# A change to a kernel

A Trainium2 kernel in raw Bass. Each change is traced through the code before it is run; then its result is given, and at the end why.

## The inputs

From the reference program:

~~~python
D_MODEL = 1024
BATCH = 1
SEQ = 512
DEPTH = 2
PLE_DIM = 256
N_EVEN = (DEPTH + 1) // 2
N_ODD = DEPTH // 2
A_WIDTH = D_MODEL // 2
A_GROUPS = 4
A_GROUP_DIM = A_WIDTH // A_GROUPS
A_CHUNK = 128
B_HEADS = 4
B_HEAD_DIM = (D_MODEL // 2) // B_HEADS
B_WIDTH = B_HEADS * B_HEAD_DIM
B_CONV = 4
B_CHUNK = 64
C_HEADS = 8
C_HEAD_DIM = D_MODEL // (2 * C_HEADS)
C_VALUE_DIM = 2 * C_HEAD_DIM
Q_BLOCK = 128
D_FF = 4 * D_MODEL
EVEN_IN = 2 * A_WIDTH + 4 * B_WIDTH + 2 * B_HEADS
NORM_EPS = 1e-6
RES_SCALE = 0.5
CHUNK = 64
CONV_DIM = D_MODEL // 2
CONV_WIDTH = 3
HG_HEADS = 4
HG_DK = 128
HG_DV = (D_MODEL // 2) // HG_HEADS
HG_FDIM = HG_HEADS * HG_DK
HG_WIDTH = HG_HEADS * HG_DV
SB_HEADS = 16
SB_HEAD_DIM = D_MODEL // SB_HEADS
SB_WIDTH = SB_HEADS * SB_HEAD_DIM
D_FF_2 = 4 * D_MODEL
N_EVEN_2 = (DEPTH + 1) // 2
N_ODD_2 = DEPTH // 2
AB_IN = 3 * CONV_DIM + 2 * HG_FDIM + 2 * HG_WIDTH
AB_MIX = CONV_DIM + HG_WIDTH
EPS = 1e-6
_drawn_inputs = setup_inputs
def setup_inputs(seed=0):
    out = dict(first_inputs(seed))
    for name, value in second_inputs(seed + 1).items():
        if name != "x":
            out[name + "_2"] = value
    return out
def setup_inputs(seed=0):
    import zlib
    import numpy as np
    out = dict(_drawn_inputs(seed))
    spreads = {}
    factors = {'gmlp_v_gain': 3.249,
     'attn_q_gain': 2.854,
     'attn_k_gain': 3.046,
     'ln_ple': 4.688,
     'norm_mix_2': 6.713,
     'norm_mlp_2': 46.01,
     'hg_norm_2': 200.0,
     'lb_logits_2': 8.0,
     'q_norm_2': 200.0,
     'k_norm_2': 200.0,
     'w_qkv_2': 8.0,
     'w_out_c_2': 8.0}
    for name, (base, spread) in spreads.items():
        noise = np.random.default_rng([zlib.crc32(name.encode()), seed]).standard_normal(out[name].shape)
        drawn = base * np.exp(spread * noise) if base else spread * noise
        out[name] = __import__('jax').numpy.asarray(drawn.astype(out[name].dtype))
    for name, factor in factors.items():
        out[name] = (out[name] * factor).astype(out[name].dtype)
    return out
~~~

## The kernel

This version passes the check below. Parts that the changes do not touch are left out, as marked.

~~~python
import math
from contextlib import ExitStack
import concourse.bass as bass
from concourse import mybir
F32 = mybir.dt.float32
F32R = mybir.dt.float32r
I32 = mybir.dt.int32
U32 = mybir.dt.uint32
ALU = mybir.AluOpType
ACT = mybir.ActivationFunctionType
AX_X = mybir.AxisListType.X
P = 128
T = 512
NT = T // P
D = 1024
ND = D // P
# ... lines 17 to 24 left out
        self.sem, self.names, self.n = sem, list(names), 0
# ... lines 26 to 30 left out
    def at(self, unit, name):
        return self.sem, unit * len(self.names) + self.names.index(name) + 1
# ... lines 33 to 35 left out
    rows, at = [], 0
# ... lines 37 to 49 left out
def program(nc: bass.Bass, dram, out, upto="end"):
    rows, col, n_tables = vector_rows()
    ctx = ExitStack()
    with ctx:
        def sb(name, shape, dt=F32):
            return ctx.enter_context(nc.sbuf_tensor(name, shape, dt))
        def sem(name):
            return ctx.enter_context(nc.semaphore(name))
# ... lines 58 to 65 left out
        sq = sb("sq", [P, 2, T])
        rb = sb("rb", [P, 2, T])
        tt = sb("tt", [P, 3, T])
        ident = sb("ident", [P, P])
        ones = sb("ones", [P, P])
# ... lines 71 to 86 left out
        ps = [ctx.enter_context(nc.psum_tensor(f"ps{i}", [P, T], F32)) for i in range(2)]
        pair = [ctx.enter_context(nc.psum_tensor(f"pair{i}", [P, 2, T], F32)) for i in range(3)]
# ... lines 89 to 154 left out
        def take(shape):
            n = int(math.prod(shape))
            a = arena[:, arena_at[0]:arena_at[0] + n]
            arena_at[0] += n
            assert arena_at[0] <= scratch_size, arena_at
            if len(shape) == 2:
                a = a.rearrange("p (a b) -> p a b", b=shape[1])
            if len(shape) == 3:
                a = a.rearrange("p (a b c) -> p a b c", b=shape[1], c=shape[2])
            return a
# ... lines 165 to 363 left out
        def setup_scalar(act):
# ... lines 365 to 369 left out
            nc.scalar.activation(neg_exp_a, gates_b[:, 0:4], ACT.Exp).then_inc(acted, 1)
            act.wait_ge(for_act, 1)
            nc.scalar.activation(small[:, 40:42], small[:, 38:40], ACT.Exp).then_inc(acted, 1)
            act.wait_ge(for_act, 2)
            nc.scalar.activation(small[:, 56:68], small[:, 44:56], ACT.Exp).then_inc(acted, 1)
# ... lines 375 to 400 left out
        def ada_product(v, layer, quarter, m):
            part, k = divmod(m, ND)
            acc, w = ada_acc[:, part, :], ada_w[:, m % 4, :]
# ... lines 404 to 412 left out
            if k == ND - 1:
                v.wait_ge(ada_read, 16 * quarter + (4 + 48 * layer + m + 1))
                nc.vector.tensor_copy(small[:, 36:37], ones[:, 0:1]).then_inc(ada_summed, 1)
        def ada_finish(v, layer):
            v.wait_ge(ada_turned, 6 * layer + 8)
            at = 48 * layer
            nc.vector.tensor_tensor(mod[:, at:at + 48], ps[6][:, 0:48], vt[:, col["ada_b_2"] + at:col["ada_b_2"] + at + 48],
                                    ALU.add).then_inc(mod_ready, 1)
# ... lines 421 to 425 left out
        def setup_vector(v):
# ... lines 427 to 436 left out
            nc.vector.tensor_copy(small[:, 33:34], ones[:, 0:1]).then_inc(consts_ready, 1)
# ... lines 438 to 463 left out
            nc.vector.tensor_copy(small[:, 34:35], ones[:, 0:1]).then_inc(for_act, 1)
# ... lines 465 to 469 left out
            nc.vector.tensor_copy(small[:, 35:36], ones[:, 0:1]).then_inc(for_act, 1)
# ... lines 471 to 474 left out
            link(nc.vector.tensor_tensor(small[:, 68:72], small[:, 56:60], small[:, 60:64], ALU.add))
            link(nc.vector.tensor_tensor(small[:, 68:72], small[:, 68:72], small[:, 64:68], ALU.add))
            link(nc.vector.reciprocal(small[:, 72:76], small[:, 68:72]))
            link(nc.vector.tensor_tensor(lb, small[:, 56:60], small[:, 72:76], ALU.mult))
            link(nc.vector.tensor_scalar(one_minus_lb, lb, -1.0, 1.0, ALU.mult, ALU.add))
# ... lines 480 to 485 left out
        norm_pe = Steps(sem("norm_pe"), ["sum"])
        norm_act = Steps(sem("norm_act"), [f"sq{k}" for k in range(ND)] + ["ln", "rstd"])
# ... lines 488 to 494 stand in the diff
        def normed(i):
# ... lines 496 to 509 stand in the diff
        def raw_low(v, i, k):
            if i in RAW_INTO:
                hi, lo = RAW_INTO[i]
                v.wait_ge(raw_hi, ND * (i - 1) + k + 1)
                nc.vector.scalar_tensor_tensor(out=lo[:, k, :], in0=h[:, k, :], scalar=norm_gain(i, k)[0],
                                               in1=hi[:, k, :].bitcast(F32), op0=ALU.mult, op1=ALU.subtract
                                               ).then_inc(raw_lo, 1)
        def norm_add(v, i, k):
# ... lines 518 to 531 stand in the diff
                              ("ln_mix_o", 0), ("ln_mlp", 8), ("ln_ple", 8)][i]
                c = col[name] + base + k
                return vt[:, c:c + 1], 0.0
            n = i - 6
            s = 24 * n + k
            return mod_gain[:, 8 * n + k:8 * n + k + 1], mod[:, s:s + 1]
# ... lines 538 to 543 stand in the diff
            nc.tensor.matmul(norm_bank(i)[:, :], ones[:, :], sq[:, 0, :], start=False, stop=True).then_inc(*norm_pe("sum"))
        def norm_root(act, i):
            act.wait_ge(*norm_pe.at(i, "sum"))
            nc.scalar.activation(rb[:, 1, :], norm_bank(i)[:, :], ACT.Ln, scale=1.0 / D, bias=eps_col
                                 ).then_inc(*norm_act("ln"))
            act.wait_ge(*norm_act.at(i, "ln"))
            nc.scalar.activation(rs[:, :], rb[:, 1, :], ACT.Exp, scale=-0.5).then_inc(*norm_act("rstd"))
# ... lines 551 to 575 left out
        def norm_vector(v, i):
# ... lines 577 to 579 left out
            v.wait_ge(*norm_act.at(i, "rstd"))
# ... lines 581 to 589 left out
        def add_chunk(v, q, j, n, gate, wide=False):
            v.wait_ge(*done(q, j))
            bank = ps[j] if wide else ps[j % 2]
            nc.vector.scalar_tensor_tensor(out=h[:, n, :], in0=bank[:, :], scalar=gate, in1=h[:, n, :],
                                           op0=ALU.mult, op1=ALU.add).then_inc(bank_free[j], 1)
# ... lines 595 to 602 left out
        def half_part(pe, name, half, n, places, mixed=None):
# ... lines 604 to 656 left out
        mlp_act = Steps(sem("mlp_act"), sum(([f"square{n}", f"hi{n}"] for n in range(8)), []))
# ... lines 658 to 686 left out
        def mlp_scalar(act, i, norm_before, next_norm):
            mid_hi, _ = mlp_tiles(i)[1]
            if norm_before in RAW_INTO:
                norm_root(act, norm_before)
            for u, q, quarter in mlp_quarters(act, i):
# ... lines 692 to 697 left out
                for n in range(8):
# ... lines 699 to 701 left out
                    nc.scalar.activation(tt[:, n % 3, :], relu[:, n % 2, :], ACT.Square).then_inc(*mlp_act(f"square{n}"))
# ... lines 703 to 711 left out
        def mlp_vector(v, i, layer2, norm_before, next_norm):
            mid_hi, mid_lo = mlp_tiles(i)[1]
            if norm_before in RAW_INTO:
                v.wait_ge(*norm_act.at(norm_before, "rstd"))
            if i == 0:
                for slot in range(4):
                    nc.vector.tensor_copy(small[:, 35:36], ones[:, 0:1]).then_inc(ada_read, 1)
                    v.wait_ge(ada_read, slot + 1)
                for slot in range(2):
                    nc.vector.tensor_copy(small[:, 35:36], ones[:, 0:1]).then_inc(ada_turned, 1)
                    v.wait_ge(ada_turned, slot + 1)
            for u, q, quarter in mlp_quarters(v, i):
                def beside(n):
                    if with_ada(i, quarter):
                        for m in ada_pieces_at(n):
                            ada_product(v, i, quarter, m)
# ... lines 728 to 757 left out
        ple_pe = Steps(sem("ple_pe"), ["p0", "p1"] + [f"proj{n}" for n in range(8)])
        ple_act = Steps(sem("ple_act"), ["p0", "p1"])
        ple_dve = Steps(sem("ple_dve"), [f"mul{n}" for n in range(8)] + ["add"])
# ... lines 761 to 763 left out
        def ple_tensor(pe, i, norm_before):
# ... lines 765 to 773 left out
            for n in range(8):
# ... lines 775 to 778 left out
                if n < 2:
                    pe.wait_ge(*ple_act.at(i, "p1"))
# ... lines 781 to 802 left out
        def ple_vector(v, i, norm_before, next_norm):
# ... lines 804 to 810 left out
            v.wait_ge(*norm_act.at(norm_before, "rstd"))
            logits(0)
            for n in range(8):
# ... lines 814 to 822 left out
                nc.vector.tensor_tensor(h[:, n, :], h[:, n, :], tt[:, n % 3, :], ALU.add).then_inc(ple_add, 1)
                if n >= 2:
                    norm_add(v, next_norm, n - 1)
                if n >= 1:
                    raw_low(v, next_norm, n - 1)
            raw_low(v, next_norm, 7)
        ple_open = sem("ple_open")
        ple_dve.names.remove("add")
        ple_add = sem("ple_add")
        def rsqrt(act, steps, unit, name, src, dst, tmp, scale):
            nc.scalar.activation(tmp, src, ACT.Ln, scale=scale, bias=eps_col).then_inc(*steps(f"{name}_ln"))
            act.wait_ge(*steps.at(unit, f"{name}_ln"))
            nc.scalar.activation(dst, tmp, ACT.Exp, scale=-0.5).then_inc(*steps(f"{name}_rs"))
# ... lines 836 to 839 left out
        gmlp_act = Steps(sem("gmlp_act"), ["sq", "v_ln", "v_rs", "nat", "hi"])
# ... lines 841 to 845 left out
        def gmlp_tensor(pe):
# ... lines 847 to 855 left out
            for g in range(4):
                gm_v = gm_vs[:, g % 2, :]
                pe.wait_ge(*freed(*gmlp_chunks(g)[1]))
                nc.tensor.matmul(ps[2][:, :], ones[:, :], gm_v, start=True, stop=True).then_inc(*gmlp_pe("mean"))
                front(g + 1, 0)
                pe.wait_ge(*gmlp_act.at(g, "sq"))
                nc.tensor.matmul(ps[3][:, :], ones[:, :], sq[:, 0, :], start=True, stop=True).then_inc(*gmlp_pe("var"))
# ... lines 863 to 874 left out
        def gmlp_scalar(act):
# ... lines 876 to 884 left out
            for g in range(4):
                act.wait_ge(*gmlp_dve.at(g, "xc"))
                nc.scalar.activation(sq[:, 0, :], gm_xc, ACT.Square).then_inc(*gmlp_act("sq"))
# ... lines 888 to 895 left out
        def gmlp_vector(v):
            for g in range(4):
# ... lines 898 to 900 left out
                nc.vector.scalar_tensor_tensor(out=gm_xc, in0=ps[2][:, :], scalar=-1.0 / P, in1=gm_v, op0=ALU.mult,
                                               op1=ALU.add).then_inc(*gmlp_dve("xc"))
                v.wait_ge(*gmlp_dve.at(g, "xc"))
                v.wait_ge(*gmlp_act.at(g, "v_rs"))
                nc.vector.tensor_tensor(gm_xc, gm_xc, rb[:, 0, :], ALU.mult).then_inc(*gmlp_dve("vn"))
                c = col["gmlp_v_gain"] + g
                v.wait_ge(*gmlp_pe.at(g, "mix"))
                nc.vector.scalar_tensor_tensor(out=blocks(gm_s), in0=blocks(ps[5][:, :]), scalar=vt[:, c:c + 1],
                                               in1=over_blocks(gmlp_bs[:, g, :]), op0=ALU.mult,
                                               op1=ALU.add).then_inc(*gmlp_dve("s"))
# ... lines 911 to 933 left out
        def gates_scalar(act):
# ... lines 935 to 943 left out
            nc.scalar.activation(ga_e, ga_e, ACT.Exp, scale=-1.0).then_inc(*gates_act("exp"))
            act.wait_ge(*gates_act.at(0, "exp"))
            nc.scalar.activation(ga_e, ga_e, ACT.Ln, bias=1.0).then_inc(*gates_act("ln"))
        def gates_first(v):
            v.wait_ge(*gates_pe.at(0, "turn"))
            logits = ps[5][:, 0:32].rearrange("p (b e) -> p b e", e=8)
            nc.vector.tensor_tensor(ga_x, logits[:, :, 4:8], gates_b[:, 4:8].unsqueeze(1).to_broadcast([P, NT, 4]),
                                    ALU.add).then_inc(*gates_dve("x"))
            nc.vector.tensor_copy(small[:, 37:38], ones[:, 0:1]).then_inc(*gates_dve("copy"))
        def gates_rest(v):
            v.wait_ge(*gates_act.at(0, "ln"))
            nc.vector.scalar_tensor_tensor(out=ga_x, in0=ga_x, scalar=0.0, in1=ga_e, op0=ALU.max,
                                           op1=ALU.add).then_inc(*gates_dve("sp"))
# ... lines 957 to 973 left out
        decay = dl_cols[:, 36:40]
# ... lines 975 to 986 left out
        delta_act = Steps(sem("delta_act"), ["kb", "kd", "vb"]
                          + sum(([f"y{l - 1}"] * (l > 1) + [f"p{l}"] for l in range(1, LEVELS)), []) + ["z", "y6", "w", "u"])
        delta_dve = Steps(sem("delta_dve"), ["decay", "x_i", "y_i", "at", "am1", "pt", "x", "y", "q_dec"]
# ... lines 990 to 1000 left out
        def delta_tensor(pe):
# ... lines 1002 to 1010 left out
            def k_sum(u):
# ... lines 1012 to 1014 left out
                nc.tensor.matmul(ps[6][:, :], ones[:, :], sq[:, 1, :], start=True, stop=True).then_inc(*dfront_pe("k_sum"))
            def q_sum(u):
# ... lines 1017 to 1019 left out
                nc.tensor.matmul(ps[7][:, :], ones[:, :], sq[:, 0, :], start=True, stop=True).then_inc(*dfront_pe("q_sum"))
            def o_sum(u):
                pe.wait_ge(*delta_out_act.at(u, "o_sq"))
                nc.tensor.matmul(ps[3][:, :], ones[:, :], dl_w, start=True, stop=True).then_inc(delta_o_sum, 1)
# ... lines 1024 to 1031 left out
            for u in range(4):
                def beside(place):
                    first, n = BESIDE.get(place, (0, 0))
                    for d in range(first, first + n, 2):
                        if u < 3:
                            dense(pe, quads["delta"] + u + 1, d // 8, x_hi, x_lo, ks=range(d % 8, d % 8 + 2))
                        else:
                            half_part(pe, "out_e", 0, d // 4, range(d % 4, d % 4 + 2), lambda k: gmlp_dve.at(k, "lo"))
# ... lines 1040 to 1060 left out
                beside("s0")
# ... lines 1062 to 1065 left out
                beside("s1")
                pe.wait_ge(*delta_act.at(u, "vb"))
                for l in range(1, LEVELS):
                    n = 2 ** l
                    pe.wait_ge(*delta_dve.at(u, f"am{l}"))
                    pe.wait_ge(*delta_dve.at(u, "x" if l == 1 else f"xm{l - 1}"))
# ... lines 1072 to 1080 stand in the diff
                    halved(4, dl_y, lambda b: packed(dl_p[:, b * 64:(b + 1) * 64], n), n, f"x{l}")
                    beside(f"b{l}")
                pe.wait_ge(*delta_dve.at(u, "xm6"))
                turned(5, dl_x, "turn6")
                beside("w")
# ... lines 1086 to 1105 left out
        def delta_scalar(act):
            def decays_first(u):
                act.wait_ge(*dfront_pe.at(u, "rows_g"))
                nc.scalar.activation(dl_eg, ps[2][:, :], ACT.Exp).then_inc(*dfront_act("eg"))
                act.wait_ge(*dfront_dve.at(u, "gc_col"))
                nc.scalar.activation(egcol, gccol, ACT.Exp).then_inc(*dfront_act("egc"))
            def decays_rest(u):
                act.wait_ge(*dfront_dve.at(u, "dt_arg"))
                nc.scalar.activation(dl_dt, dl_dt, ACT.Exp).then_inc(*dfront_act("dt"))
                act.wait_ge(*dfront_dve.at(u, "kd_arg"))
                nc.scalar.activation(kdcol, kdcol, ACT.Exp).then_inc(*dfront_act("kd_col"))
# ... lines 1117 to 1120 left out
            def squared(u, x):
                buf, c = {"q": (dl_q, 0), "k": (dl_k, 1)}[x]
                act.wait_ge(*dfront_act.at(u, f"{x}_s"))
                nc.scalar.activation(sq[:, c, :], buf, ACT.Square).then_inc(*dfront_act(f"{x}_sq"))
# ... lines 1125 to 1136 left out
            def o_high(u):
                act.wait_ge(*delta_out_dve.at(u, "o_g"))
                nc.scalar.activation(m_hi[:, 4 + u, :], tt[:, 0, :], ACT.Copy).then_inc(*delta_out_act("o_hi"))
# ... lines 1140 to 1150 left out
            for u in range(4):
# ... lines 1152 to 1161 left out
                scaled(dl_kb, ps[6], becol, "kb")
# ... lines 1163 to 1167 left out
                    o_root(u - 1)
                for l in range(1, LEVELS):
# ... lines 1170 to 1182 stand in the diff
                    if l == 6:
                        if u < 3:
# ... lines 1185 to 1202 left out
                nc.scalar.activation(dl_w, dl_o, ACT.Square).then_inc(*delta_out_act("o_sq"))
            o_root(3)
            o_high(3)
        def delta_vector(v):
# ... lines 1207 to 1258 left out
            def k_normal(u):
                v.wait_ge(*dfront_act.at(u, "k_rs"))
                nc.vector.tensor_tensor(dl_k, dl_k, rb[:, 1, :], ALU.mult).then_inc(*dfront_dve("k_n"))
# ... lines 1262 to 1288 left out
            for u in range(4):
# ... lines 1290 to 1295 left out
                nc.vector.tensor_copy(decay, blocks(dl_eg)[:, :, P - 1:P].rearrange("p b o -> p (b o)")
                                      ).then_inc(*delta_dve("decay"))
                nc.vector.tensor_copy(blocks(dl_x), over_blocks(ident[:, :])).then_inc(*delta_dve("x_i"))
                nc.vector.tensor_copy(blocks(dl_y), over_blocks(ident[:, :])).then_inc(*delta_dve("y_i"))
                v.wait_ge(*delta_pe.at(u, "kk"))
                front_own(u, "dtb")
                nc.vector.tensor_tensor(dl_at, ps[4][:, :], dl_dtb, ALU.mult).then_inc(*delta_dve("at"))
# ... lines 1303 to 1321 left out
                for l in range(1, LEVELS):
# ... lines 1323 to 1328 left out
                    nc.vector.tensor_tensor(left(dl_x, n), left(dl_x, n), packed(ps[4][:, 0:T // 2], n), ALU.add
                                            ).then_inc(*delta_dve(f"xm{l}"))
# ... lines 1331 to 1339 stand in the diff
                        if l == 5:
# ... lines 1341 to 1377 left out
        class Front:
            def __init__(self, name, out, q, k, v, nat):
                self.out, self.raw = out, name == "attn"
                self.quad, self.q, self.k, self.v, self.nat = name, q, k, v, nat
                self.q_summed, self.k_summed, self.v_turned = (sem(f"{name}_{x}") for x in ("q_sum", "k_sum", "v_turn"))
                self.q_rooted = Steps(sem(f"{name}_q_root"), ["sq", "q_ln", "q_rs"])
                self.k_rooted = Steps(sem(f"{name}_k_root"), ["sq", "k_ln", "k_rs"])
                self.v_nat, self.q_n, self.k_n = (sem(f"{name}_{x}") for x in ("v_nat", "q_n", "k_n"))
# ... lines 1386 to 1419 left out
            def q_sum(self, pe, w, bank):
                if w >= 8:
                    return
                pe.wait_ge(*self.q_rooted.at(w, "sq"))
# ... lines 1424 to 1427 left out
                nc.tensor.matmul(bank[:, :], ones64[:, :], sq[:, 0, :], start=True, stop=True).then_inc(self.q_summed, 1)
            def k_sum(self, pe, w, bank, bank_read=None):
                if w >= 8:
                    return
                pe.wait_ge(*self.k_rooted.at(w, "sq"))
# ... lines 1433 to 1436 left out
                nc.tensor.matmul(bank[:, :], ones64[:, :], sq[:, 1, :], start=True, stop=True).then_inc(self.k_summed, 1)
# ... lines 1438 to 1458 left out
            def squared(self, act, x, w):
# ... lines 1460 to 1465 left out
                nc.scalar.activation(sq[:, c, :], buf, ACT.Square).then_inc(*root("sq"))
# ... lines 1467 to 1479 left out
            def q_normal(self, v, w, gain):
                v.wait_ge(*self.q_rooted.at(w, "q_rs"))
                nc.vector.scalar_tensor_tensor(out=self.q[w % 2], in0=self.q[w % 2], scalar=gain, in1=rb[:, 0, :],
                                               op0=ALU.mult, op1=ALU.mult).then_inc(self.q_n, 1)
            def k_normal(self, v, w, gain):
                v.wait_ge(*self.k_rooted.at(w, "k_rs"))
                nc.vector.scalar_tensor_tensor(out=self.k[w % 2], in0=self.k[w % 2], scalar=gain, in1=rb[:, 1, :],
                                               op0=ALU.mult, op1=ALU.mult).then_inc(self.k_n, 1)
        N_ITEMS = 8 * NT
        def item(g):
# ... lines 1490 to 1509 stand in the diff
        def at_col(g, what):
            c = 8 * (g % 4) + 2 * ("max", "sum", "inv", "lam").index(what)
            return at_small[:, c:c + 2]
        def at_bank(u):
            return ps[1] if u < 7 else ps[7]
        def attn_constants():
            for c in range(NT):
                last = nc.vector.tensor_scalar(at_bias[:, c * P:(c + 1) * P], idx[:, :], -1.0, float(384 - c * P),
                                               ALU.mult, ALU.add)
            last.then_inc(bias_made, 1)
            nc.vector.wait_ge(bias_made, 1)
            nc.vector.tensor_scalar(at_o, at_bias, 0.0, BIG, ALU.is_lt, ALU.mult).then_inc(bias_made, 1)
            nc.vector.wait_ge(bias_made, 2)
            nc.vector.tensor_tensor(at_bias, at_bias, at_o, ALU.add).then_inc(bias_made, 1)
            nc.vector.wait_ge(bias_made, 3)
            nc.vector.tensor_scalar(at_dist, at_bias, -1.0, None, ALU.mult).then_inc(bias_made, 1)
        def attn_tensor(pe):
            f = at_front
            def scores(g):
                if g >= N_ITEMS:
                    return
                u, i, b, n = item(g)
# ... lines 1532 to 1546 stand in the diff
                pe.wait_ge(f.v_nat, u + 1)
                if u + 2 < 8:
                    pe.wait_ge(*f.q_rooted.at(u + 2, "q_ln"))
                for kb in range(NT):
                    last = nc.tensor.matmul(at_bank(u)[:, kb * P:T], at_nat[:, kb * P:(kb + 1) * P], at_w[:, kb, kb * P:T],
                                            start=(kb == 0), stop=(kb == NT - 1), skip_group_check=True)
                last.then_inc(at_pv, 1)
            def o_sum(u, bank):
                pe.wait_ge(*at_mix.at(u, "o_sq"))
                nc.tensor.matmul(bank[:, :], ones[:, :], at_sq, start=True, stop=True).then_inc(at_o_summed, 1)
# ... lines 1557 to 1565 left out
            for g in range(N_ITEMS):
                u, i, b, n = item(g)
                f.parts(pe, u, i, 0)
# ... lines 1569 to 1575 stand in the diff
                f.parts(pe, u, i, 1)
                if i == 3:
# ... lines 1578 to 1586 left out
        def attn_scalar(act):
            f = at_front
            def exps(g):
                if g >= N_ITEMS:
                    return
# ... lines 1592 to 1598 stand in the diff
                act.wait_ge(at_pv, u + 1)
                nc.scalar.activation(at_o, at_bank(u)[:, :], ACT.Copy).then_inc(*at_mix("o_raw"))
                act.wait_ge(*at_mix.at(u, "o_raw"))
                nc.scalar.activation(at_sq, at_o, ACT.Square).then_inc(*at_mix("o_sq"))
# ... lines 1603 to 1605 left out
            def o_high(u):
                act.wait_ge(at_o_t, u + 1)
                nc.scalar.activation(m_hi[:, u, :], tt[:, 0, :], ACT.Copy).then_inc(at_o_hi, 1)
# ... lines 1609 to 1625 left out
            for g in range(N_ITEMS):
# ... lines 1627 to 1639 left out
                act.wait_ge(at_turn, g + 1)
                nc.scalar.activation(at_w[:, 0:b + 1, b * P:(b + 1) * P],
                                     pair[g % 3][:, 0, 0:n].rearrange("p (k t) -> p k t", t=P), ACT.Copy).then_inc(at_kept, 1)
# ... lines 1643 to 1647 left out
                if (u, i) == (6, 1):
                    f.taken(act, "v", 7, sq[:, 0, :])
# ... lines 1650 to 1652 left out
            o_root(7, ps[6])
            o_high(7)
# ... lines 1655 to 1671 stand in the diff
                                               op1=ALU.mult).then_inc(at_o_t, 1)
            def rest(u):
# ... lines 1674 to 1680 stand in the diff
            full_low(v, 3, 0, at_w)
            f.rooted(v, "q", 0)
# ... lines 1683 to 1692 left out
            full_low(v, 3, 7, at_w)
            maxima(0)
# ... lines 1695 to 1701 stand in the diff
                nc.vector.tensor_scalar(at_col(g, "lam"), at_col(g, "inv"), neg_lam, None, ALU.mult).then_inc(*at_share("lam"))
                nc.vector.tensor_scalar(p0, p0, at_col(g, "inv")[:, 0:1], None, ALU.mult).then_inc(*at_share("p0"))
                v.wait_ge(*at_share.at(g, "p0"))
                nc.vector.scalar_tensor_tensor(out=p0, in0=p1, scalar=at_col(g, "lam")[:, 1:2], in1=p0, op0=ALU.mult,
                                               op1=ALU.add).then_inc(*at_share("diff"))
                for n_out in out_ends(u, i, 0):
                    add_half(v, "out_o", 0, n_out, 1.0)
                if g == 0:
                    f.rooted(v, "k", 1)
# ... lines 1711 to 1717 stand in the diff
                    f.k_normal(v, u + 1, k_gain)
                if i == 2 and u:
# ... lines 1720 to 1725 left out
        st_q, st_k = [take([T]) for _ in range(2)], [take([T]) for _ in range(2)]
        st_v, st_nat = take([T]), take([T])
        st_log = [take([2, T]) for _ in range(3)]
# ... lines 1729 to 1734 left out
        st_item = Steps(sem("st_item"), ["sp", "sum", "lb", "lw"])
# ... lines 1736 to 1738 left out
        def stick_tensor(pe):
            f = st_front
# ... lines 1741 to 1747 stand in the diff
                if g >= 3:
                    pe.wait_ge(st_kept, g - 2)
                for r in range(2):
                    half = slice(64 * r, 64 * r + 64)
                    nc.tensor.matmul(pair[g % 3][:, r, 0:n], st_q[u % 2][half, b * P:(b + 1) * P],
                                     st_k[u % 2][half, 0:n], start=True, stop=False)
                for r in range(2):
                    last = nc.tensor.matmul(pair[g % 3][:, r, n - P:n], ident_r[:, :], barred[:, :], start=False, stop=True)
                last.then_inc(st_z, 1)
            def values(u):
# ... lines 1758 to 1761 left out
                for kb in range(NT):
                    for r in range(2):
                        last = nc.tensor.matmul(pv_bank(u)[64 * r:64 * r + 64, kb * P:T],
                                                st_nat[:, kb * P + 64 * r:kb * P + 64 * r + 64],
                                                st_w[:, r, kb, kb * P:T], start=(kb == 0), stop=(kb == NT - 1),
# ... lines 1767 to 1773 left out
            for g in range(3):
                scores(g)
# ... lines 1776 to 1782 stand in the diff
                    for kb in range(b + 1):
                        last = nc.tensor.transpose(pair[g % 3][:, r, kb * P:(kb + 1) * P],
                                                   st_log[g % 3][:, r, kb * P:(kb + 1) * P], ident[:, :])
# ... lines 1786 to 1796 left out
        def stick_scalar(act):
            f = st_front
# ... lines 1799 to 1805 stand in the diff
                act.wait_ge(*st_soft.at(g, "abs"))
                nc.scalar.activation(buf, buf, ACT.Exp, scale=-1.0).then_inc(*st_soft("exp"))
# ... lines 1808 to 1818 left out
            soft(1)
# ... lines 1820 to 1826 stand in the diff
                if i == 0 and u:
# ... lines 1828 to 1837 left out
                nc.scalar.activation(st_w[:, :, 0:b + 1, b * P:(b + 1) * P],
                                     pair[g % 3][:, :, 0:n].rearrange("p r (k t) -> p r k t", t=P), ACT.Copy
# ... lines 1840 to 1842 left out
                if (u, i) == (6, 1):
                    f.taken(act, "v", 7, sq[:, 0, :])
# ... lines 1845 to 1847 left out
        def stick_vector(v):
# ... lines 1849 to 1853 left out
                                        ).then_inc(st_lo, 1)
# ... lines 1855 to 1861 stand in the diff
                nc.vector.scalar_tensor_tensor(out=sp, in0=z, scalar=0.0, in1=buf, op0=ALU.max, op1=ALU.add
                                               ).then_inc(*st_item("sp"))
                v.wait_ge(*st_item.at(g, "sp"))
                for r in range(2):
                    back = st_sp[:, r, 0:n][:, ::-1]
                    last = nc.vector.tensor_tensor_scan(st_sum[:, r, 0:n][:, ::-1], back, back, 0.0, ALU.add, ALU.max)
                last.then_inc(*st_item("sum"))
                for n_out in out_ends(*divmod(g - 1, NT), 1):
# ... lines 1870 to 1919 left out
        def hgrn_tensor(pe):
# ... lines 1921 to 1936 left out
            def o_sum(u):
                pe.wait_ge(*hout_act.at(u, "o_sq"))
                nc.tensor.matmul(ps[6][:, :], ones[:, :], sq[:, 0, :], start=True, stop=True).then_inc(hout_sum, 1)
# ... lines 1940 to 1962 left out
            for u in range(4):
                def beside(l):
                    first, n = HGRN_BESIDE[l]
                    for d in range(first, first + n, 2):
                        if u < 3:
                            x = "fgqv"[d // 8]
                            read = hout_act.at(u - 1, "o_ln") if u else freed(*hgrn_chunk(0, "f"))
                            whole(hgrn_chunk(u + 1, x), range(d % 8, d % 8 + 2), (ps[6], read) if x == "q" else None)
                        else:
                            half_part(pe, "out_ab", 0, d // 4, range(d % 4, d % 4 + 2), lambda k: conv_dve.at(k, "lo"))
# ... lines 1973 to 2011 left out
        def hgrn_scalar(act):
# ... lines 2013 to 2040 left out
            def decay(u, l):
                steps = hgrn_act if l else hfront_act
                e = hg_es[:, (LEVELS * u + l) % 2, :]
                act.wait_ge(*d_made(u, l))
                nc.scalar.activation(e, e, ACT.Abs).then_inc(*steps(f"abs{l}"))
                act.wait_ge(*steps.at(u, f"abs{l}"))
                nc.scalar.activation(e, e, ACT.Exp, scale=-1.0).then_inc(*steps(f"e{l}"))
# ... lines 2048 to 2050 left out
            def o_high(u):
                act.wait_ge(*hout_dve.at(u, "o_g"))
                nc.scalar.activation(m_hi[:, 4 + u, :], tt[:, 0, :], ACT.Copy).then_inc(*hout_act("o_hi"))
# ... lines 2054 to 2063 left out
            for u in range(4):
                decay(u, 1)
                nc.scalar.activation(hg_eb, hg_bs[:, u % 2, :], ACT.Exp).then_inc(*hgrn_act("eb"))
                decay(u, 2)
                act.wait_ge(*hgrn_dve.at(u, "kd_arg"))
                nc.scalar.activation(hg_kd, hg_kd, ACT.Exp).then_inc(*hgrn_act("kd"))
                if u:
                    o_root(u - 1)
                decay(u, 3)
                act.wait_ge(*hgrn_pe.at(u, "v_turn"))
                nc.scalar.activation(hg_vn, ps[7][:, :], ACT.Copy).then_inc(*hgrn_act("vn"))
# ... lines 2075 to 2083 stand in the diff
                    logs(u + 1)
                decay(u, 6)
                if u < 3:
                    plain(u + 1, "q", hg_qs[:, (u + 1) % 2, :])
                    decay(u + 1, 0)
# ... lines 2089 to 2092 left out
                nc.scalar.activation(sq[:, 0, :], hg_o, ACT.Square).then_inc(*hout_act("o_sq"))
            o_root(3)
            o_high(3)
        def hgrn_vector(v):
# ... lines 2097 to 2119 left out
            def forget(u):
                q, j = hgrn_chunk(u, "f")
                v.wait_ge(*freed(q, j))
                nc.vector.tensor_scalar(hg_f, hg_f, one_minus_lb[:, u:u + 1], lb[:, u:u + 1], ALU.mult, ALU.add
                                        ).then_inc(*hfront_dve("f"))
                v.wait_ge(*hfront_dve.at(u, "f"))
                nc.vector.tensor_scalar(hg_ks[:, u % 2, :], hg_f, -1.0, 1.0, ALU.mult, ALU.add).then_inc(*hfront_dve("k"))
# ... lines 2127 to 2188 left out
            for u in range(4):
# ... lines 2190 to 2215 left out
                    gated(u - 1)
                v.wait_ge(*hgrn_act.at(u, "eb"))
# ... lines 2218 to 2228 stand in the diff
                out_part(5)
                joined(u, 6)
# ... lines 2231 to 2239 left out
                for b in (1, 2):
                    s, last_token = slice(b * P, (b + 1) * P), (b + 1) * P - 1
                    v.wait_ge(*hgrn_dve.at(u, f"s{b - 1}"))
                    nc.vector.scalar_tensor_tensor(out=hg_s[:, b, :], in0=hg_s[:, b - 1, :],
                                                   scalar=hg_eb[:, last_token:last_token + 1], in1=ps[7][:, s],
                                                   op0=ALU.mult, op1=ALU.add).then_inc(*hgrn_dve(f"s{b}"))
# ... lines 2246 to 2254 left out
        def project(name, next_norm, mixed, layer2=None):
            return (lambda e: project_tensor(e, name, mixed), lambda e: project_scalar(e, name, next_norm),
                    lambda e: project_vector(e, name, layer2, next_norm))
        def mlp(i, norm_before, next_norm, layer2=None):
# ... lines 2259 to 2323 left out
        def _(sp):
# ... lines 2325 to 2328 left out
        def _(pool):
# ... lines 2330 to 2332 left out
        def _(pe):
# ... lines 2334 to 2340 left out
        def _(act):
# ... lines 2342 to 2348 left out
        def _(v):
# ... lines 2350 to 2375 left out
~~~

## The check

Each version is built for the chip and then run in the instruction-level simulator with its race detector on. The run must end, and the outputs must be finite and agree with the reference within bounds. A version can fail by a data race, a semaphore race, a deadlock, NaN or inf, wrong values, a read of memory that it has not written, or a refusal by the build. The simulator fills memory that was never written with NaN and refuses most reads of bytes that still belong to an earlier tile.

## Change 1, to the kernel above

~~~diff
--- before.py
+++ after.py
@@ -488,7 +488,7 @@
         norm_dve = Steps(sem("norm_dve"), [f"acc{k}" for k in range(1, ND - 1)])
         full_act = Steps(sem("full_act"), [f"hi{k}" for k in range(ND)])
         full_dve = Steps(sem("full_dve"), ["t0", "t1"] + sum(([f"lo{k}", f"t{k + 2}"] for k in range(6)), []) + ["lo6", "lo7"])
-        raw_hi, raw_lo = sem("raw_hi"), sem("raw_lo")
+        raw_hi, raw_lo, raw_sum = sem("raw_hi"), sem("raw_lo"), sem("raw_sum")
         X, M = (x_hi, x_lo), (m_hi, m_lo)
         RAW_INTO = {1: X, 2: X, 3: M, 4: X, 5: X}
         FULL = [0, 3, 6, 7, 8, 9]
@@ -496,14 +496,14 @@
             if i in RAW_INTO:
                 return lambda k: (raw_lo, ND * (i - 1) + k + 1)
             return lambda k: full_dve.at(FULL.index(i), f"lo{k}")
-        def squares(k):
+        def squares(i, k):
             if k == 0:
                 return rb[:, 1, :]
-            return sq[:, 0, :] if k == ND - 1 else ps[5 + 2 * (k % 2)][:, :]
+            return sq[:, 0, :] if k == ND - 1 and i not in RAW_INTO else ps[5 + 2 * (k % 2)][:, :]
         def norm_square(act, i, k):
             if k >= 2:
                 act.wait_ge(*norm_dve.at(i, f"acc{max(k - 2, 1)}"))
-            nc.scalar.activation(squares(k), h[:, k, :], ACT.Square).then_inc(*norm_act(f"sq{k}"))
+            nc.scalar.activation(squares(i, k), h[:, k, :], ACT.Square).then_inc(*norm_act(f"sq{k}"))
             if i in RAW_INTO:
                 nc.scalar.activation(RAW_INTO[i][0][:, k, :], h[:, k, :], ACT.Identity, scale=norm_gain(i, k)[0]
                                      ).then_inc(raw_hi, 1)
@@ -518,14 +518,17 @@
             v.wait_ge(*norm_act.at(i, f"sq{k}"))
             if k >= 2:
                 v.wait_ge(*norm_dve.at(i, f"acc{k - 1}"))
-            nc.vector.tensor_tensor(rb[:, 1, :], rb[:, 1, :], squares(k), ALU.add).then_inc(*norm_dve(f"acc{k}"))
+            nc.vector.tensor_tensor(rb[:, 1, :], rb[:, 1, :], squares(i, k), ALU.add).then_inc(*norm_dve(f"acc{k}"))
         def norm_add_behind(v, i, k):
             if k >= 2:
                 norm_add(v, i, k - 1)
             if k >= 1:
                 raw_low(v, i, k - 1)
-            if k == ND - 1:
+            if k == ND - 1 and i in RAW_INTO:
                 raw_low(v, i, k)
+                v.wait_ge(*norm_act.at(i, "sq7"))
+                v.wait_ge(*norm_dve.at(i, "acc6"))
+                nc.vector.tensor_tensor(rb[:, 1, :], rb[:, 1, :], squares(i, k), ALU.add).then_inc(raw_sum, 1)
         def norm_gain(i, k):
             if i < 6:
                 name, base = [("ln_mix_e", 0), ("ln_mlp", 0), ("ln_ple", 0),
@@ -538,6 +541,10 @@
         def norm_bank(i):
             return ps[4] if i in (1, 4) else ps[2]
         def norm_tensor(pe, i):
+            if i in RAW_INTO:
+                pe.wait_ge(raw_sum, i)
+                nc.tensor.matmul(norm_bank(i)[:, :], ones[:, :], rb[:, 1, :], start=True, stop=True).then_inc(*norm_pe("sum"))
+                return
             pe.wait_ge(*norm_dve.at(i, "acc6"))
             nc.tensor.matmul(norm_bank(i)[:, :], ones[:, :], rb[:, 1, :], start=True, stop=False)
             pe.wait_ge(*norm_act.at(i, "sq7"))
@@ -1072,9 +1079,9 @@
                     if l > 1:
                         turned(5, dl_x, f"turn{l - 1}")
                     halved(7, dl_am, lambda b: left(dl_x[:, b * P:(b + 1) * P], n), n, f"p{l}")
-                    if l == 1 and u < 3:
+                    beside(f"a{l}")
+                    if l == 2 and u < 3:
                         rows(u + 1)
-                    beside(f"a{l}")
                     pe.wait_ge(*delta_act.at(u, f"p{l}"))
                     if l == 1:
                         pe.wait_ge(*delta_dve.at(u, "y"))
@@ -1170,13 +1177,12 @@
                     if l > 1:
                         taken(dl_y, 5, f"y{l - 1}")
                     taken(dl_p, 7, f"p{l}", T // 2)
-                    if l == 1 and u < 3:
+                    if l == 2 and u < 3:
                         decays_first(u + 1)
-                    if l == 3:
-                        if u < 3:
-                            decays_rest(u + 1)
-                        if u:
-                            o_high(u - 1)
+                    if l == 3 and u:
+                        o_high(u - 1)
+                    if l == 4 and u < 3:
+                        decays_rest(u + 1)
                     if l == 5 and u < 3:
                         silu(u + 1, "q")
                         silu(u + 1, "k")
@@ -1331,9 +1337,8 @@
                     if u < 3:
                         if l == 1:
                             conv(u + 1, 0)
-                        if l == 2:
+                        if l == 3:
                             decays(u + 1)
-                        if l == 3:
                             conv(u + 1, 1)
                         if l == 4:
                             conv(u + 1, 2, range(2))
@@ -1490,20 +1495,21 @@
             u, i = divmod(g, NT)
             b = NT - 1 - i
             return u, i, b, (b + 1) * P
+        def rising(g):
+            u, b = divmod(g, NT)
+            return u, b, b, (b + 1) * P
         arena_at[0] = 0
         at_q, at_k = [take([T]) for _ in range(2)], [take([T]) for _ in range(2)]
         at_v, at_nat = take([T]), take([T])
-        at_pr = [take([2, T]) for _ in range(2)]
+        at_pr = [take([2, T]) for _ in range(3)]
         at_w = take([NT, T])
         at_bias, at_o, at_sq, at_rb, at_ln = take([T]), take([T]), take([T]), take([T]), take([T])
-        at_dist = sb("at_dist", [P, T], F32R)[:, :]
-        at_eyes = sb("at_eyes", [P, 2, P], F32R)
-        at_eye = [at_eyes[:, i, :] for i in range(2)]
+        at_dist = sb("at_dist", [P, T])[:, :]
         at_small = take([4 * 8])
         bias_made = sem("bias_made")
         at_front = Front("attn", "out_o", at_q, at_k, at_v, at_nat)
         at_z, at_turn, at_pv, at_o_summed = sem("at_z"), sem("at_turn"), sem("at_pv"), sem("at_o_sum")
-        at_max, at_exp, at_kept, at_eyed = sem("at_max"), sem("at_exp"), sem("at_kept"), sem("at_eyed")
+        at_max, at_exp, at_kept, at_sloped = sem("at_max"), sem("at_exp"), sem("at_kept"), sem("at_sloped")
         at_share = Steps(sem("at_share"), ["inv", "lam", "p0", "diff"])
         at_mix = Steps(sem("at_mix"), ["o_raw", "o_sq", "o_ln", "o_rs"])
         at_o_t, at_o_hi, at_o_lo = sem("at_o_t"), sem("at_o_hi"), sem("at_o_lo")
@@ -1532,15 +1538,12 @@
                 if i == 0:
                     pe.wait_ge(f.q_n, u + 1)
                     pe.wait_ge(f.k_n, u + 1)
-                    pe.wait_ge(at_eyed, u + 1)
                 if g >= 3:
                     pe.wait_ge(at_kept, g - 2)
                 for r in range(2):
                     half = slice(64 * r, 64 * r + 64)
-                    nc.tensor.matmul(pair[g % 3][:, r, 0:n], at_q[u % 2][half, b * P:(b + 1) * P],
-                                     at_k[u % 2][half, 0:n], start=True, stop=False)
-                for r in range(2):
-                    last = nc.tensor.matmul(pair[g % 3][:, r, 0:n], at_eye[u % 2], at_dist[:, T - n:T], start=False, stop=True)
+                    last = nc.tensor.matmul(pair[g % 3][:, r, 0:n], at_q[u % 2][half, b * P:(b + 1) * P],
+                                            at_k[u % 2][half, 0:n], start=True, stop=True)
                 last.then_inc(at_z, 1)
             def values(u):
                 pe.wait_ge(at_kept, NT * u + NT)
@@ -1569,7 +1572,7 @@
                 pe.wait_ge(*at_share.at(g, "diff"))
                 for kb in range(b + 1):
                     last = nc.tensor.transpose(pair[g % 3][:, 0, kb * P:(kb + 1) * P],
-                                               at_pr[g % 2][:, 0, kb * P:(kb + 1) * P], ident[:, :])
+                                               at_pr[g % 3][:, 0, kb * P:(kb + 1) * P], ident[:, :])
                 last.then_inc(at_turn, 1)
                 if i == 0 and u:
                     o_sum(u - 1, ps[1])
@@ -1592,7 +1595,7 @@
                 u, i, b, n = item(g)
                 act.wait_ge(at_max, g + 1)
                 for r in range(2):
-                    nc.scalar.activation(at_pr[g % 2][:, r, 0:n], pair[g % 3][:, r, 0:n], ACT.Exp,
+                    nc.scalar.activation(at_pr[g % 3][:, r, 0:n], at_pr[g % 3][:, r, 0:n], ACT.Exp,
                                          bias=at_col(g, "max")[:, r:r + 1], accum_out=at_col(g, "sum")[:, r:r + 1]
                                          ).then_inc(at_exp, 1)
             def raw(u):
@@ -1655,17 +1658,21 @@
         def attn_vector(v):
             f = at_front
             k_gain = vt[:, col["attn_k_gain"]:col["attn_k_gain"] + 1]
-            def eye(u):
-                if u == 0:
-                    v.wait_ge(bias_made, 4)
-                nc.vector.tensor_scalar(at_eye[u % 2], ident[:, :], 0.5 ** (u + 1), None, ALU.mult).then_inc(at_eyed, 1)
             def maxima(g):
                 if g >= N_ITEMS:
                     return
                 u, i, b, n = item(g)
                 v.wait_ge(at_z, g + 1)
-                nc.vector.tensor_reduce(at_col(g, "max"), pair[g % 3][:, :, 0:n], AX_X, ALU.max, negate=True
-                                        ).then_inc(at_max, 1)
+                if g == 0:
+                    v.wait_ge(bias_made, 4)
+                if g >= 3:
+                    v.wait_ge(at_turn, g - 2)
+                sloped = at_pr[g % 3][:, :, 0:n]
+                nc.vector.scalar_tensor_tensor(out=sloped, in0=at_dist[:, T - n:T].unsqueeze(1).to_broadcast([P, 2, n]),
+                                               scalar=0.5 ** (u + 1), in1=pair[g % 3][:, :, 0:n], op0=ALU.mult,
+                                               op1=ALU.add).then_inc(at_sloped, 1)
+                v.wait_ge(at_sloped, g + 1)
+                nc.vector.tensor_reduce(at_col(g, "max"), sloped, AX_X, ALU.max, negate=True).then_inc(at_max, 1)
             def turned_o(u):
                 v.wait_ge(*at_mix.at(u, "o_rs"))
                 nc.vector.scalar_tensor_tensor(out=tt[:, 0, :], in0=at_o, scalar=sub_gain, in1=at_rb, op0=ALU.mult,
@@ -1674,7 +1681,6 @@
                 v.wait_ge(at_o_hi, u + 1)
                 nc.vector.tensor_tensor(m_lo[:, u, :], tt[:, 0, :], m_hi[:, u, :].bitcast(F32), ALU.subtract
                                         ).then_inc(at_o_lo, 1)
-            eye(0)
             v.wait_ge(*norm_act.at(3, "rstd"))
             full(v, 3, 0, at_w)
             full(v, 3, 1, at_w)
@@ -1695,7 +1701,7 @@
             maxima(1)
             for g in range(N_ITEMS):
                 u, i, b, n = item(g)
-                p0, p1 = at_pr[g % 2][:, 0, 0:n], at_pr[g % 2][:, 1, 0:n]
+                p0, p1 = at_pr[g % 3][:, 0, 0:n], at_pr[g % 3][:, 1, 0:n]
                 v.wait_ge(at_exp, 2 * g + 2)
                 nc.vector.reciprocal(at_col(g, "inv"), at_col(g, "sum")).then_inc(*at_share("inv"))
                 v.wait_ge(*at_share.at(g, "inv"))
@@ -1711,7 +1717,6 @@
                 maxima(g + 2)
                 if i == 0 and u < 7:
                     f.q_normal(v, u + 1, q_gain_o)
-                    eye(u + 1)
                 if i == 1 and u:
                     turned_o(u - 1)
                 if i == 1 and u < 7:
@@ -1741,7 +1746,7 @@
             def scores(g):
                 if g >= N_ITEMS:
                     return
-                u, i, b, n = item(g)
+                u, i, b, n = rising(g)
                 if i == 0:
                     pe.wait_ge(f.q_n, u + 1)
                     pe.wait_ge(f.k_n, u + 1)
@@ -1776,7 +1781,7 @@
             f.part(pe, "k", 1, range(0, 8))
             f.q_sum(pe, 1, ps[1])
             for g in range(N_ITEMS):
-                u, i, b, n = item(g)
+                u, i, b, n = rising(g)
                 f.parts(pe, u, i, 0)
                 pe.wait_ge(st_weight, g + 1)
                 for r in range(2):
@@ -1799,7 +1804,7 @@
             def soft(g):
                 if g >= N_ITEMS:
                     return
-                u, i, b, n = item(g)
+                u, i, b, n = rising(g)
                 buf = st_log[g % 3][:, :, 0:n]
                 act.wait_ge(st_z, g + 1)
                 nc.scalar.activation(buf, pair[g % 3][:, :, 0:n], ACT.Abs).then_inc(*st_soft("abs"))
@@ -1820,7 +1825,7 @@
             f.squared(act, "k", 1)
             f.q_root(act, 1, ps[1])
             for g in range(N_ITEMS):
-                u, i, b, n = item(g)
+                u, i, b, n = rising(g)
                 buf = st_log[g % 3][:, :, 0:n]
                 act.wait_ge(*st_item.at(g, "lw"))
                 nc.scalar.activation(buf, buf, ACT.Exp).then_inc(st_weight, 1)
@@ -1855,7 +1860,7 @@
             f.q_normal(v, 0, q_gain_s)
             f.k_normal(v, 0, k_gain)
             for g in range(N_ITEMS):
-                u, i, b, n = item(g)
+                u, i, b, n = rising(g)
                 z, buf = pair[g % 3][:, :, 0:n], st_log[g % 3][:, :, 0:n]
                 sp, total = st_sp[:, :, 0:n], st_sum[:, :, 0:n]
                 v.wait_ge(*st_soft.at(g, "ln"))
@@ -2075,9 +2080,9 @@
                 decay(u, 4)
                 act.wait_ge(*hgrn_pe.at(u, "k_turn"))
                 nc.scalar.activation(hg_kn, ps[5][:, :], ACT.Copy).then_inc(*hgrn_act("kn"))
+                decay(u, 5)
                 if u < 3:
                     gates(u + 1)
-                decay(u, 5)
                 if u:
                     o_high(u - 1)
                 if u < 3:
@@ -2218,11 +2223,10 @@
                 nc.vector.tensor_tensor(hg_qd, hg_qs[:, u % 2, :], hg_eb, ALU.mult).then_inc(*hgrn_dve("qd"))
                 take_level(u, 3)
                 out_part(3)
-                if u < 3:
-                    forget(u + 1)
                 joined(u, 5)
                 to_boundary(u, 6)
                 if u < 3:
+                    forget(u + 1)
                     gate(u + 1)
                 take_level(u, 4)
                 out_part(4)
~~~

### Trace

1. The hunks, in order.
 - Norm names: adds semaphore `raw_sum`. `squares` takes `i`, so for norms in `RAW_INTO` the square of chunk 7 goes to `ps[7]` instead of `sq[:, 0, :]`.
 - `norm_add_behind`: at k = 7 for a raw norm, adds one more accumulation into `rb[:, 1, :]` and increments `raw_sum`.
 - `norm_tensor`: for a raw norm, waits `raw_sum >= i`, then issues one matmul into `norm_bank(i)`.
 - Delta: `rows(u + 1)` and `decays_first` move from l = 1 to l = 2, `decays` from 2 to 3, `decays_rest` from 3 to 4.
 - Attention: `at_pr` gets three slots, `at_dist` becomes F32, and `at_eyes` and `at_eyed` go. The slope is added by Vector into `at_pr[g % 3]`, with `at_sloped`. `exps` works in place.
 - Stick: `item` becomes `rising`, with b = 0..3.
 - Hgrn: `gates(u + 1)` moves after `decay(u, 5)`, and `forget(u + 1)` after `to_boundary(u, 6)`.

2. Squares, norm 1. `norm_square` at k = 7 waits for `acc5`, then writes `ps[5 + 2 * 1]` = `ps[7]`. That bank last held sq5, read by `acc5`. The chain is k = 1 → 7, 2 → 5, 3 → 7, 4 → 5, 5 → 7, 6 → 5, 7 → 7, so no square is overwritten before its add. Scalar writes PSUM in fp32, and Vector takes a single PSUM input, both of which the Trainium skill's PSUM page allows. The reuse closes on the `acc5` wait.

3. The last add in `norm_add_behind`. At k = 7 it does `norm_add(6)` (acc6), `raw_low(6)`, `raw_low(7)`, then waits `sq7` and `acc6`, adds, and increments `raw_sum`. `rb[:, 1, :]` is ordered by `acc6`, and `ps[7]` by `sq7`. The later `norm_root` write of `rb[:, 1, :]` waits `norm_pe` sum, which follows the matmul that waited for `raw_sum`. Both accesses are ordered.

4. `raw_sum` arithmetic. `pe.wait_ge(raw_sum, i)` for i = 1, 2, 3, 4, 5 needs one increment for every raw norm, in order. The only printed increment is inside `norm_add_behind` at `k == ND - 1`, and it is new, so an unchanged left-out line can reach it only by calling that helper. Question: does every raw norm's Vector side call the helper at k = 7?

5. Norm 3 has `RAW_INTO[3] = M`, and `norm_gain` names it `ln_mix_o`, the norm following the first `ln_ple`. Its squares are summed in `ple_vector` with `next_norm` = 3. That body, unchanged, reads: `if n >= 2: norm_add(v, next_norm, n - 1)`, `if n >= 1: raw_low(v, next_norm, n - 1)`, and after the loop `raw_low(v, next_norm, 7)`.
 - n = 0: neither.
 - n = 1: `raw_low(0)`.
 - n = 2: `norm_add(1)`, `raw_low(1)`.
 - n = 7: `norm_add(6)`, `raw_low(6)`.
 - After the loop: `raw_low(7)`, and the function ends at `ple_open = sem("ple_open")`.
 This spells out the helper by hand. It never adds `squares(3, 7)` and never increments `raw_sum`.

6. Could left-out lines 814 to 822, inside that loop, call the helper? A call with k = 7 would repeat `norm_add(6)` and `raw_low(7)`, increments that the printed lines already supply. `raw_lo` counts `ND * (i - 1) + k + 1`, and `norm_dve` counts six names per unit, so duplicates would disagree with those constants in the passing code. The helper is not called there.

7. Values at the wait. Norm 1 gives `raw_sum` = 1 and norm 2 gives 2, both through the helper if the left-out projection and MLP loops use it. At norm 3, `norm_tensor(pe, 3)` waits for 3. `norm_root(act, 3)` waits `norm_pe.at(3, "sum")` = 4, which comes only from `norm_tensor`. `attn_vector` waits `norm_act.at(3, "rstd")` before its first `full(v, 3, 0, at_w)`. The next increment belongs to norm 4, whose residual adds lie after attention on the same Vector queue. Tensor, Scalar and Vector all stop, and nothing can raise the count from 2. The call list is left out, but the norm order comes from `norm_gain` and the per-unit counting of `norm_pe`.

8. Delta, which runs before norm 1. At l = 2 Tensor runs `beside("a2")`, `rows(u + 1)`, then waits `p2`. Scalar takes `p2` and then runs `decays_first`, waiting `rows_g`. Tensor reaches `rows` without needing `p2`, so that wait is met. `gc_col` is produced in left-out lines. Consumer and `decays` each move one level later, keeping their distance, while `decays_rest` at l = 4 still follows `decays` at l = 3. No printed line shows a fault.

9. Attention, if it were reached. `maxima(g)` for g ≥ 3 waits `at_turn >= g - 2`, the turn of item g - 3, which read the same `at_pr` slot. Slot p1 was read by `diff`, which that turn waited for. `maxima(3)` is called at g = 1, needing `at_turn` 1 from item 0, whose `diff` is already issued. The maximum reads after `at_sloped`, and `exps` after `at_max`. Those accesses are ordered. The operand count is legal: one SBUF and one PSUM tensor with an immediate.
 Arena: 6T + 6T + 4T + 5T + 32 = 21T + 32 elements. Stick uses at least 6T for its fronts and 6T for `st_log`, plus `st_sp`, `st_sum` and `st_w`, whose indices span 2T, 2T and 8T, for 24T. If those come from the arena too, the third slot fits.

10. Stick and hgrn. `rising` has Tensor, Scalar and Vector agree on b. `values` waits on all items through left-out lines. In hgrn, `gates` and `forget` shift on Scalar and Vector, with the waits inside `gates` left out. Both lie beyond the norm 3 wait.

11. The firmest finding is the missing third increment of `raw_sum`. It is independent of timing and comes before the attention, stick and hgrn changes can run. The build has no printed reason to object to these operands. The forecast is a hang at `pe.wait_ge(raw_sum, 3)`.

Verdict before the run: it deadlocks (chance of passing: 4 in 100).

### Result

The version deadlocked.

~~~text
DeadlockException: Deadlock detected!
simulate(): machine quiescent with 64 timeline(s) still parked — deadlock:
  core 0 I-1211: parked on SemWait { wait: SyncWait { sync_type: semaphore, id: 106, ant_name: Some("mm_done"), wait_mode: sem_ge_reg, wait_value: None, wait_reg: Some("Pool_tmp_1207") }, receive_overhead_ns: 8 }
  core 0 I-13442: parked on SemWait { wait: SyncWait { sync_type: semaphore, id: 136, ant_name: Some("norm_pe"), wait_mode: sem_ge_imm, wait_value: Some(4), wait_reg: None }, receive_overhead_ns: 8 }
  core 0 I-16668: parked on SemWait { wait: SyncWait { sync_type: semaphore, id: 137, ant_name: Some("norm_act"), wait_mode: sem_ge_imm, wait_value: Some(40), wait_reg: None }, receive_overhead_ns: 7 }
[cut]
~~~

## Trying a fix

Steps 4 to 7 found this fault. `norm_pe` has one name per unit, so I-13442's value 4 is norm 3's "sum"; `norm_act` has ten, so I-16668's 40 is norm 3's "rstd". `ple_vector` must supply the missing add and third `raw_sum` increment, for raw norms only.

~~~diff
--- before.py
+++ after.py
@@ -833,4 +833,8 @@
                 if n >= 1:
                     raw_low(v, next_norm, n - 1)
+            if next_norm in RAW_INTO:
+                v.wait_ge(*norm_act.at(next_norm, "sq7"))
+                v.wait_ge(*norm_dve.at(next_norm, "acc6"))
+                nc.vector.tensor_tensor(rb[:, 1, :], rb[:, 1, :], squares(next_norm, 7), ALU.add).then_inc(raw_sum, 1)
             raw_low(v, next_norm, 7)
         ple_open = sem("ple_open")
~~~

`norm_add` at n = 7 has issued "acc6", and Scalar issues "sq7" before the last `raw_hi`, so the added waits can be met. The sum then holds all eight squares and `raw_sum` reaches 3. Placing the add before `raw_low` of chunk 7 puts the read of `ps[7]` ahead of the last `raw_lo` increment. The main risk is a second fault in the attention, stick or hgrn edits, which the hang kept from running. Chance of passing: 77 in 100.

The patched version passed the check.

The run confirms that the missing add and increment for norm 3 were the fault that hung the run (the patched version was not run on a chip), and the patch cures it. It keeps the whole change. Chunk 7's `raw_low` for norm 3 now queues behind the add. In `norm_add_behind` the add follows that call. No run tested the other hunks alone.

## Why change 1 failed

The rule that decides this case: a wait whose target rises with the unit can pass only if increments that do not themselves depend on that wait bring the semaphore to the target. With `pe.wait_ge(raw_sum, i)` in `norm_tensor` and increments of 1, that takes one increment for each raw norm, whichever path serves it.

In the kernel before the change `norm_tensor` waited on `acc6` and `sq7`, and the hand-written loop in `ple_vector` supplied `acc6`.

A chip would hang too (not run). The Trainium skill's page on debugging hangs names unsatisfiable semaphore waits as a cause.

The trace in hindsight. The forecast was right, and by the real cause. Steps 5 and 7 decided it, and both hold. The message agrees with step 7's inference about norm order; Tensor's own wait on `raw_sum` is not among the printed lines. Step 6 reasoned about left-out lines, and the patched version supports it: one add put in by hand after the loop was enough. Steps 8 and 10 rested partly on left-out waits, and step 9 on an unseen stick allocation. The patched version keeps the delta, attention, stick and hgrn edits, so the simulator accepts them together, which says nothing of a chip. Step 7 also assumed that left-out loops call the helper for norms 1 and 2; the stop at norm 3 fits that.

To carry over. When a consumer's wait moves to a new semaphore that one helper increments, list every producer path for each index the wait takes, and look for a function that spells out the helper's sequence by hand.
